# A change to a kernel

A Trainium2 kernel in raw Bass. Each change is traced through the code before it is run; then its result is given, and at the end why.

## The inputs

From the reference program:

~~~python
D_MODEL = 1024
BATCH = 1
SEQ = 256
DEPTH = 2
GRID_W = 64
CTX_LEN = 256
EPS = 1e-6
FOURIER_HEADS = 4
FOURIER_HEAD_DIM = D_MODEL // 8
FOURIER_WIDTH = FOURIER_HEADS * FOURIER_HEAD_DIM
HEAD_DIM = 64
N_Q_HEADS = (D_MODEL // 2) // HEAD_DIM
N_KV_HEADS = 2
GQA_GROUP = N_Q_HEADS // N_KV_HEADS
ATTN_WIDTH = N_Q_HEADS * HEAD_DIM
KV_WIDTH = N_KV_HEADS * HEAD_DIM
Q_END = FOURIER_WIDTH + ATTN_WIDTH
IN_WIDTH = Q_END + 2 * KV_WIDTH
MIX_WIDTH = FOURIER_WIDTH + ATTN_WIDTH
WINDOW = 128
BLOCK = 128
ROPE_THETA = 10000.0
POOL_WINDOWS = (2, 4, 8, 16)
POOL_GROUP = D_MODEL // len(POOL_WINDOWS)
FFN_HIDDEN = ((-(-8 * D_MODEL // 3)) + 255) // 256 * 256
N_EVEN = (DEPTH + 1) // 2
N_ODD = DEPTH // 2
DEPTH_2 = 1
DN_HEADS = 8
DN_HEAD_DIM = 128
DN_W = DN_HEADS * DN_HEAD_DIM
DN_CONV = 4
DN_CHUNK = 64
NSA_HEADS = 16
NSA_GROUPS = 4
NSA_REP = NSA_HEADS // NSA_GROUPS
NSA_HEAD_DIM = 64
NSA_W = NSA_HEADS * NSA_HEAD_DIM
NSA_KV_W = NSA_GROUPS * NSA_HEAD_DIM
NEG = -1e30
def setup_inputs(seed=0):
    out = dict(first_inputs(seed))
    for name, value in second_inputs(seed + 1).items():
        if name != "x":
            out[name + "_2"] = value
    return out
def setup_inputs(seed=0):
    import zlib
    import numpy as np
    out = dict(_drawn_inputs(seed))
    spreads = {}
    factors = {'ctx': 2.927,
     'norm_mix_g': 3.026,
     'attn_sink': 64.0,
     'norm_mix_2': 4.391,
     'dn_out_norm_2': 8.0,
     'nsa_q_norm_2': 8.0,
     'nsa_k_norm_cmp_2': 200.0,
     'nsa_k_norm_slc_2': 92.262,
     'nsa_k_norm_win_2': 34.4,
     'cmp_pos_k_2': 8.0,
     'cmp_pos_v_2': 29.736,
     'norm_mlp_2': 12.586}
    for name, (base, spread) in spreads.items():
        noise = np.random.default_rng([zlib.crc32(name.encode()), seed]).standard_normal(out[name].shape)
        drawn = base * np.exp(spread * noise) if base else spread * noise
        out[name] = __import__('jax').numpy.asarray(drawn.astype(out[name].dtype))
    for name, factor in factors.items():
        out[name] = (out[name] * factor).astype(out[name].dtype)
    return out
~~~

## The kernel

This version passes the check below. Parts that the changes do not touch are left out, as marked.

~~~python
from contextlib import ExitStack
import numpy as np
import concourse.bass as bass
from concourse import mybir
F32 = mybir.dt.float32
F32R = mybir.dt.float32r
ALU = mybir.AluOpType
ACT = mybir.ActivationFunctionType
AX = mybir.AxisListType.X
D = 1024
T = 256
KT = 8
EPS = 1e-6
NH0 = 22
NH2 = 32
# ... lines 16 to 40 left out
    for layer in range(2):
# ... lines 42 to 87 left out
NCON = []
# ... lines 89 to 96 left out
class Mark:
# ... lines 98 to 101 left out
    def up(self, *steps):
        self.n += 1
        for s in steps:
            assert self.value.setdefault(s, self.n) == self.n, s
        return self.sem, 1
# ... lines 107 to 110 left out
    def at(self, *step):
        step = step[0] if len(step) == 1 else step
        return self.sem, self.value[step] if self.counted else 0
# ... lines 114 to 116 left out
    def wait_ge(self, sem, value):
        if self.seen.get(id(sem), 0) < value:
            self.seen[id(sem)] = value
            self.eng.wait_ge(sem, value)
# ... lines 121 to 129 left out
    def take(self, *until):
        i = self.n % self.count
        self.n += 1
        before, self.until[i] = self.until[i], until
        return i, before
class Flow:
# ... lines 136 to 175 left out
    def take(self, name, ahead=AHEAD):
        n = self.unit
        c, o, size = UNITS[n]
        assert PLAN[c][0] == name, (name, PLAN[c])
        if o == 0:
            assert c == self.chunk, (name, c, self.chunk)
            self.chunk += 1
        self.unit += 1
        new = self.split_to(n)
        for k in range(n + 1, min(n + ahead + 1, len(UNITS))):
            if k >= self.split:
                if self.uheld[k % NUNIT] or not self.may_load(UNITS[k][0]):
                    break
                new += self.split_to(k)
        self.fetch()
        return n, new
    def done(self, n):
        self.uheld[n % NUNIT] = False
# ... lines 194 to 229 left out
def program(nc, a):
    ctx = ExitStack()
    with ctx:
        area = [ctx]
        def sb(name, shape, dt=F32):
            return area[-1].enter_context(nc.sbuf_tensor("sb_" + name, shape, dt))
        def sem(name):
            return ctx.enter_context(nc.semaphore(name))
# ... lines 238 to 242 left out
        RG, RO, RA = (0, 1, 2), (3, 7), (4, 5, 6)
# ... lines 244 to 253 left out
        con = [sb("con0", [128, NCON[0]]), None, None]
        h = sb("h", [128, KT, T])
        xh = sb("xh", [128, KT, T], F32R)
        xl = sb("xl", [128, KT, T], F32R)
        sq = sb("sq", [128, KT, T])
# ... lines 259 to 273 left out
        con[1] = sb("con1", [128, NCON[1]])
# ... lines 275 to 283 left out
        xch = sb("xch", [128, KT, T], F32R)
        xcl = sb("xcl", [128, KT, T], F32R)
# ... lines 286 to 300 left out
        con[2] = sb("con2", [128, NCON[2]])
# ... lines 302 to 356 left out
        hh2 = sb("hh2", [128, NH2, T], F32R)
        hl2 = sb("hl2", [128, NH2, T], F32R)
        close()
        def K(name, lo=0, hi=None):
            i, s, e = CON[name]
            return con[i][:, s + lo:(e if hi is None else s + hi)]
        def C(name, lo=0, hi=None):
            s, e = COLS[name]
            return col[:, s + lo:(e if hi is None else s + hi)]
# ... lines 366 to 376 left out
        def unit_of(n):
            c, o, size = UNITS[n]
            return chunk(c)[:, o:o + size], whi[:, n % NUNIT, 0:size], wlo[:, n % NUNIT, 0:size]
        def lo_done(n):
            return lo_dve.at(n)
        ones, ident = K("ones"), K("ident")
# ... lines 383 to 393 left out
        Wl = flat(sq[:, 0:4, :]).rearrange("p (n c) -> p n c", n=16)
        us = qk[:, 0:8, :].rearrange("p h (t d) -> p h t d", t=2)
# ... lines 396 to 403 left out
        def ps_of(step):
            return bank[bank_of.get(step, 0)]
        def ta_of(step):
            return tmp[:, act_tmp.get(step, 0), :]
        def tv_of(step):
            return tmp[:, 3 + dve_tmp.get(step, 0), :]
        def tensor_program(te):
            P, F = Waiter(te), Flow()
            turn, until_of = {}, {}
            def take(of, step, *until):
                b = of[turn.get(of, 0) % len(of)]
                turn[of] = turn.get(of, 0) + 1
                for mark, s in until_of.get(b, ()):
                    P.wait_ge(*mark.at(s))
                until_of[b] = until
                bank_of[step] = b
                return bank[b]
            def mm3(out, wh, wl, rh, rl, start, stop, skip=False):
                te.matmul(out, wh, rh, start=start, stop=False, skip_group_check=skip)
                te.matmul(out, wh, rl, start=False, stop=False, skip_group_check=skip)
                return te.matmul(out, wl, rh, start=False, stop=stop, skip_group_check=skip)
            def product(n, rh, rl, ready, out):
                _, hi, lo = unit_of(n)
                P.wait_ge(*lo_done(n))
                for k in range(KT):
                    P.wait_ge(*dve.at(ready, k))
                    c = slice(k * 128, (k + 1) * 128)
                    end = mm3(out, hi[:, c], lo[:, c], rh[:, k, :], rl[:, k, :], k == 0, k == KT - 1)
                F.done(n)
                return end
            def column_sums(out, src, c, ones_):
                for t in range(2):
                    end = te.matmul(out(t), src[:, c + t * 128:c + (t + 1) * 128], ones_, start=True, stop=True)
                return end
            def mean_square(norm, k):
                if k == 0:
                    for t in range(2):
                        take(RA, ("ms", norm, t), (act, ("sd", norm)))
                P.wait_ge(*act.at("sq", norm, k))
                for t in range(2):
# ... lines 444 to 465 stand in the diff
                F.used(F.raw("adaT0"))
                c = F.raw("ada0")
                w = chunk(c)
                P.wait_ge(*landed(c))
                P.wait_ge(*act.at("csil"))
                for k in (2 * i, 2 * i + 1):
                    for e in range(2):
                        o = (k % 2) * 1024 + e * 512
                        end = te.matmul(ps_of(("row", e))[0:2, :], csil[:, k, :], w[:, o:o + 512], start=k == 0, stop=k == KT - 1)
                end.then_inc(*pe.up(("ada0", i)))
                F.used(c)
                if i == 1:
                    P.wait_ge(s_con0, 16)
                    for k in range(KT):
                        mean_square("mix0", k)
            ps = take(RA, "shift", (dve, "shift"))
            P.wait_ge(*act.at("row", 1))
            for j in range(8):
                end = te.transpose(ps[:, 2 * j:2 * j + 2], fTrow[:, j * 128:(j + 1) * 128], ident[0:2, 0:2])
            end.then_inc(*pe.up("shift"))
            for k in range(KT):
                mean_square("ctx", k)
            spread("mix0")
            def rotate(n):
                P.wait_ge(*act.at("qraw", n))
                P.wait_ge(s_con1, 16)
                ps = take(RA, ("rot", n), (dve, ("rotated", n)))
# ... lines 493 to 504 stand in the diff
                    spread("ctx")
            rotate(3)
            for j in range(4):
                u, _ = F.take("mixin")
                ps = take(RG, ("f", j), (act, ("f", j)))
                product(u, xh, xl, "mix0", ps[:, 0:T]).then_inc(*pe.up(("f", j), ("unit", u)))
                if j % 2:
                    F.used(F.raw("adaT0"))
            u, _ = F.take("mixin")
            ps = take(RG, ("q", 4), (act, ("qraw", 4)))
            product(u, xh, xl, "mix0", ps[:, 0:T]).then_inc(*pe.up(("q", 4)))
            ps = take(RG, "kc", (act, "kc"))
            product(u, xch, xcl, "ctx", ps[:, 0:T]).then_inc(*pe.up("kc", ("unit", u)))
            rotate(4)
            u, _ = F.take("mixin")
            _, hi, lo = unit_of(u)
            P.wait_ge(*lo_done(u))
            for e, (rh, rl) in enumerate(((xh, xl), (xch, xcl))):
                for t in range(2):
                    ps = take(RG, ("v", e, t), (act, ("v", e, t)))
                    q = slice(t * 128, (t + 1) * 128)
                    for k in range(KT):
                        c = slice(k * 128, (k + 1) * 128)
                        end = mm3(ps[:, 0:128], rh[:, k, q], rl[:, k, q], hi[:, c], lo[:, c], k == 0, k == KT - 1)
                    end.then_inc(*pe.up(("v", e, t), ("unit", u)) if (e, t) == (1, 1) else pe.up(("v", e, t)))
            F.done(u)
            def scores0(i):
                j, t = PAIRS0[i]
                two = [take(RA if i < 4 else RAS, ("s", i, u), (dve, ("smax", i, u))) for u in range(2)]
# ... lines 534 to 536 left out
                for part in range(2):
                    for u in range(2):
                        p = slice(64 * u, 64 * u + 64)
                        end = te.matmul(two[u][:, part * T:(part + 1) * T], qT[p, j, t * 128:(t + 1) * 128], kT[p, part, :], start=True, stop=True)
                end.then_inc(*pe.up(("s", i)))
            def turn0(i):
                for u in range(2):
                    P.wait_ge(*pool.at("dg0", i))
                    ps = take(RA if i < 2 else RAS, ("pt", i, u), (act, ("pt", i, u)))
# ... lines 546 to 548 left out
            def values0(i):
# ... lines 550 to 554 left out
                for k in range(4):
                    for u in range(2):
                        o = ps_of(("o", j))[64 * u:64 * u + 64, t * 128:(t + 1) * 128]
                        end = te.matmul(o, v0[:, k // 2, k % 2, 64 * u:64 * u + 64], PTs[:, i % 2, u, k * 128:(k + 1) * 128],
                                        start=k == 0, stop=k == 3, skip_group_check=True)
                end.then_inc(*pe.up(("pv", i)))
            def fourier_features(hd, w):
                for t in range(2):
                    ps = take(RG, ("g", hd, t), (act, ("g", hd, t)))
                    P.wait_ge(*act.at("f", hd))
                    te.matmul(ps[:, 0:T], fT[:, hd, t * 128:(t + 1) * 128], w[:, 0:T], start=True, stop=True).then_inc(*pe.up(("g", hd, t)))
            def fourier_tokens(hd, w):
                ps = take(RG, ("fo", hd), (dve, ("a", hd)))
# ... lines 568 to 579 left out
                    scores0(i)
                if 0 <= i - 2 < N0:
                    turn0(i - 2)
                if 0 <= i - 1 < 4:
                    fourier_tokens(i - 1, w)
                    if i == 4:
                        F.used(c_dft)
                if i < 4:
                    fourier_features(i, w)
                if 0 <= i - 3 < N0:
                    values0(i - 3)
                if 2 <= i < 10:
                    F.used(F.raw("adaT0"))
            for j in range(8):
                u, _ = F.take("mixout")
                ps = take(RG, ("mo", j), (dve, ("h", "ffn0", j)))
                product(u, ah, al, "a", ps[:, 0:T]).then_inc(*pe.up(("mo", j), ("unit", u)))
            mean_square_rest("ffn0")
            pe.note("layer0")
            spread("ffn0")
            def swiglu(layer, norm, after):
                F.past(EXTRA[2][0])
                later = iter(ADA_LATER[layer])
                def ada_later():
                    of, _ = next(later)
# ... lines 605 to 611 stand in the diff
                        ada_later()
                pe.note(("x", norm))
                n = 0
                for j in range(8):
                    ps = take(RG, ("down", layer, j), (dve, ("h", after, j)))
                    for k in range(NH0):
                        if n % 8 == 0:
                            u, _ = F.take(f"w2_{layer}")
                            _, hi, lo = unit_of(u)
                            P.wait_ge(*lo_done(u))
                        P.wait_ge(*dve.at("hid", layer, k))
                        c = slice((n % 8) * 128, (n % 8 + 1) * 128)
                        end = mm3(ps[:, 0:T], hi[:, c], lo[:, c], hh[:, k, :], hl[:, k, :], k == 0, k == NH0 - 1)
                        steps = [("unit", u)] * (n % 8 == 7) + [("down", layer, j)] * (k == NH0 - 1)
                        if steps:
                            end.then_inc(*pe.up(*steps))
                        if n % 8 == 7:
                            F.done(u)
                            if n % 16 == 15 and ADA_DOWN[layer](n // 16):
                                ada_later()
                        n += 1
                mean_square_rest(after)
                pe.note(("hid", layer))
                spread(after)
            swiglu(0, "ffn0", "mix1")
            for g in range(4):
                if g % 2 == 0:
                    u, _ = F.take("poolw", 1)
                    _, hi, lo = unit_of(u)
                    P.wait_ge(*lo_done(u))
                for t in range(2):
                    ps = take(RG, ("z", g, t), (act, ("z", g, t)))
                    q = slice(t * 128, (t + 1) * 128)
                    for c in range(2):
                        P.wait_ge(*dve.at("mix1", 2 * g + c))
                        o = (g % 2) * 512 + c * T
                        end = mm3(ps[:, 0:T], xh[:, 2 * g + c, q], xl[:, 2 * g + c, q], hi[:, o:o + T], lo[:, o:o + T], c == 0, c == 1)
                    end.then_inc(*pe.up(("z", g, t), ("unit", u)) if g % 2 and t else pe.up(("z", g, t)))
                if g % 2:
                    F.done(u)
# ... lines 652 to 655 left out
            for j in range(8):
                ps = take(RG, ("pool", j), (dve, ("h", "ffn1", j)))
# ... lines 658 to 668 left out
            for k in range(KT):
# ... lines 670 to 672 left out
            _, hi, lo = unit_of(u)
            P.wait_ge(*lo_done(u))
            for t in range(2):
                ps = take(RG, ("gt", t), (dve, ("gt", t)))
                q = slice(t * 128, (t + 1) * 128)
                for k in range(KT):
                    P.wait_ge(*dve.at("mix2", k))
                    c = slice(k * 64, (k + 1) * 64)
                    end = mm3(ps[:, 0:64], xh[:, k, q], xl[:, k, q], hi[:, c], lo[:, c], k == 0, k == KT - 1)
                end.then_inc(*pe.up(("gt", t), ("unit", u)) if t else pe.up(("gt", t)))
            F.done(u)
            def f1_squares(j):
                ps = take(RA, ("hs", j), (act, ("hsd", j)))
                hs = ps[:, 0:8].rearrange("p (t c) -> p t c", t=2)
                for e in range(2):
                    P.wait_ge(*act.at("f1sq", j - 1 + e))
                    end = column_sums(lambda t: hs[:, t, 2 * e:2 * e + 2], sq[:, (j - 1 + e) % 4, :], 0, heads2)
                end.then_inc(*pe.up(("hs", j)))
            def f1_spread(j):
                ps = take(RA, ("hb", j), (dve, ("nq", j)))
                P.wait_ge(*dve.at("hrs", j))
                for e in range(2):
                    for t in range(2):
                        o = e * T + t * 128
                        for u, p in enumerate(HALVES):
                            c = 2 * e + u
                            end = te.matmul(ps[p, o:o + 128], columns(hdev[:, j // 2 % 2, t, c:c + 1], 64), ident, start=True, stop=True)
                end.then_inc(*pe.up(("hb", j)))
            def f1(j):
                u, _ = F.take("f1")
                ps = take(RG, ("f1", j), (act, ("f1", j)))
                product(u, xh, xl, "mix2", ps[:, 0:T]).then_inc(*pe.up(("f1", j), ("unit", u)))
# ... lines 705 to 710 left out
            def hidden(e):
                ps = take(RO, ("hidden", e), (act, ("hidden", e)))
                P.wait_ge(*dve.at("blocks", e))
                for half in range(2):
# ... lines 715 to 717 left out
                    for l in range(16):
                        ll = 16 * half + l
                        p = HALVES[ll % 2]
                        end = te.matmul(ps[p, 0:128], bk[:, ll, :], w[:, l * 128:(l + 1) * 128], start=ll < 2, stop=ll >= 30, skip_group_check=True)
                    end.then_inc(*pe.up(("cw1", 2 * e + half)))
                    F.used(c)
            def compressed(e):
                ps = take(RA, ("hidT", e), (dve, ("hidT", e)))
# ... lines 726 to 728 left out
            def compressed2(e):
                P.wait_ge(*dve.at("gelu", e))
                if e == 0:
                    ps = take(RA, "kcmp", (dve, "kcn"))
                    te.matmul(ps[:, 0:60], C("w2k"), hx[:, 1, :], start=True, stop=True).then_inc(*pe.up("kcmp"))
                    ps = take(RA, "kcsq", (dve, "kcvar"))
                    P.wait_ge(*act.at("kcsq"))
                    te.matmul(ps[:, 0:60], blk, hx[:, 2, :], start=True, stop=True).then_inc(*pe.up("kcsq"))
                else:
                    ps = take(RA, "vcmp", (dve, "vcx"))
# ... lines 739 to 742 left out
            def cmp_scores(t):
                two = [take((RA, RO)[t], ("cs", t, u), (dve, ("cs", t, u))) for u in range(2)]
# ... lines 745 to 751 left out
            def cmp_turn(t):
                P.wait_ge(*dve.at("pc", t))
                ps = take(RA, ("ptc", t), (act, ("ptc", t)))
                for g in range(4):
                    end = te.transpose(ps[:, g * 128:(g + 1) * 128], pcs[:, t, 4 * g:4 * g + 4, :].rearrange("p r c -> p (r c)"), ident)
                end.then_inc(*pe.up(("ptc", t)))
            def ns_scores(i):
                aa, r, e = PAIRS2[i]
                n = aa * 4 + r
                two = [take((RO, RA, RAS)[min(i, 2)], ("ns", i, u), (dve, ("nsmax", i, u))) for u in range(2)]
                P.wait_ge(*dve.at("nq", n))
                P.wait_ge(*dve.at("nq", 8 + 2 * e + aa))
                for lo, hi, keys in ((0, 128, 128), (128, 384, T)):
                    for u in range(2):
                        p = slice(64 * u, 64 * u + 64)
                        q = nq[p, n, 0:128] if lo == 0 else nq[p, n, 128:T]
                        end = te.matmul(two[u][:, lo:hi], q, ksw[p, 2 * e + aa, 0:keys], start=True, stop=True)
# ... lines 769 to 797 left out
            def values2(e):
                two = [take(RG, ("vsw", e, t), (act, ("vsw", e, t))) for t in range(2)]
                for k in range(KT):
                    if k % 4 == 0:
                        u, _ = F.take("tm1")
                        _, hi, lo = unit_of(u)
                        P.wait_ge(*lo_done(u))
# ... lines 805 to 808 left out
                    if k % 4 == 3:
                        end.then_inc(*pe.up(("unit", u), ("vsw", e)) if k == 7 else pe.up(("unit", u)))
# ... lines 811 to 842 left out
            def f2_later(s):
# ... lines 844 to 846 left out
                if j < 16 and j % 2:
                    ps = take(RAS, ("qks", j), (dve, ("qkv", j)))
                    for e in range(2):
                        P.wait_ge(*act.at("qksq", j - 1 + e))
                        end = column_sums(lambda t: ps[:, 2 * t + e:2 * t + e + 1], sq[:, j % 8 - 1 + e, :], 0, ones[:, 0:1])
                    end.then_inc(*pe.up(("qks", j)))
                if j >= 16:
                    P.wait_ge(*dve.at("conv", j))
                    ps = take(RAS, ("vt", j), (act, ("vt", j)))
                    for t in range(2):
                        end = te.transpose(ps[:, t * 128:(t + 1) * 128], sq[:, j % 8, t * 128:(t + 1) * 128], ident)
                    end.then_inc(*pe.up(("vt", j)))
            step = 2
            for s, j in enumerate(F2):
                if STEPS2[s]:
                    attn_head(step)
                u, _ = F.take("f2")
                ps = take(RGS, ("f2", j), (dve, ("f2", j)))
                product(u, xh, xl, "mix2", ps[:, 0:T]).then_inc(*pe.up(("f2", j), ("unit", u)))
                f2_later(s)
                if STEPS2[s]:
                    attn_tail(step)
                    step += 1
# ... lines 870 to 872 left out
            def fill_z(j):
                u, _ = F.take("f3")
                ps = take(RO, ("zz", j), (dve, ("zz", j)))
                product(u, xh, xl, "mix2", ps[:, 0:T]).then_inc(*pe.up(("zz", j), ("unit", u)))
            def gated(name, j, rh, rl, ready, of):
                ps = take(of, (name, j), (dve, (name, j)))
                u, _ = F.take(name)
                product(u, xh, xl, "mix2", ps[:, 0:T]).then_inc(*pe.up((name, j, 0), ("unit", u)))
                u, _ = F.take(name)
                product(u, rh, rl, ready, ps[:, T:2 * T]).then_inc(*pe.up((name, j, 1), ("unit", u)))
            fillers = iter(range(16))
            def fill(n=1):
                for _ in range(n):
                    j = next(fillers)
# ... lines 887 to 890 left out
            def decay(hd):
                ps = take(RA, ("decay", hd), (act, ("decay", hd)))
                P.wait_ge(*dve.at("rg", hd))
                r = rg[:, hd % 2, :]
                te.matmul(ps[:, 0:T], K("mgt"), r[:, 0:T], start=True, stop=False, skip_group_check=True)
                te.matmul(ps[:, 128:T], ones, r[:, T:384], start=False, stop=True, skip_group_check=True)
                te.matmul(ps[:, T:384], K("mgt"), r[:, T:384], start=True, stop=True, skip_group_check=True).then_inc(*pe.up(("decay", hd)))
            def products(hd):
                kT_, qT_ = qk[:, 8 + hd, :], qk[:, hd, :]
                P.wait_ge(*dve.at("conv", 7))
                ps = take(RG, ("qkp", hd), (dve, ("Mq", hd)))
                te.matmul(ps[:, 0:T], kT_[:, 0:128], qT_, start=True, stop=True)
                te.matmul(ps[:, T:384], kT_[:, 128:T], qT_[:, 128:T], start=True, stop=True).then_inc(*pe.up(("qkp", hd)))
                ps = take(RG, ("kkp", hd), (dve, ("W", hd)))
# ... lines 905 to 913 left out
            def level_first(n):
                P.wait_ge(*pool.at("mask", 0, n))
                ps = take(RA, ("first", n), (dve, ("X", 0, n)))
                for c in range(4):
                    for p in HALVES:
                        end = te.matmul(ps[p, c * 64:(c + 1) * 64], Wl[p, 4 * n + c, :], ident[p, p], start=True, stop=True)
                end.then_inc(*pe.up(("first", n)))
            def level_up(lv, n):
                ps = take(RA, ("lup", lv, n), (act, ("M", lv, n)))
# ... lines 923 to 932 left out
            def level_down(lv, n):
                P.wait_ge(*act.at("M", lv, n))
                P.wait_ge(*dve.at("Y", lv - 1, n))
                ps = take(RG, ("ldown", lv, n), (dve, ("Y", lv, n)))
                if lv < 6:
                    for c in range(4):
                        m = slice(c * 64, (c + 1) * 64)
                        for p in HALVES if lv < 5 else HALVES[0:1]:
                            te.matmul(ps[p, m], XY[p, n, 1, c, :], Msb[p, n, m], start=True, stop=True)
                    for c in range(4):
                        m = slice(c * 64, (c + 1) * 64)
                        for p in HALVES:
                            end = te.matmul(ps[p, T + c * 64:T + (c + 1) * 64], Msb[p, n, m], XY[p, n, 1, c, :], start=True, stop=True)
                else:
                    for c in range(4):
                        m = slice(c * 64, (c + 1) * 64)
# ... lines 949 to 959 left out
            for t in range(2):
                for g in range(2):
                    ps = take(RA, ("u", t, g), (dve, ("u", t, g)))
# ... lines 963 to 972 left out
                if t == 0:
                    for g in range(2):
                        ps = take(RA, ("wu", g), (dve, ("v2", g)))
                        P.wait_ge(*dve.at("u", 0, g))
                        for c in range(4):
                            hd = 4 * g + c
                            end = te.matmul(ps[:, c * 128:(c + 1) * 128], Wc[:, hd, :], us[:, hd, 0, :], start=True, stop=True)
                        end.then_inc(*pe.up(("wu", g)))
                    fill()
            for p2 in range(4):
                ps = take(RG, ("od", p2), (dve, ("od", p2)))
                for e in range(2):
# ... lines 985 to 987 left out
                    te.matmul(ps[:, e * T:(e + 1) * T], us[:, hd, 0, :], Mq[:, hd, 0:T], start=True, stop=False, skip_group_check=True)
                    end = te.matmul(ps[:, e * T + 128:(e + 1) * T], us[:, hd, 1, :], Mq[:, hd, T:384], start=False, stop=True, skip_group_check=True)
                end.then_inc(*pe.up(("od", p2)))
                if p2 == 0:
                    sums = take(RO, "odss", (dve, "odvar"))[:, 0:16].rearrange("p (t n) -> p t n", t=2)
                P.wait_ge(*act.at("odsq", p2))
                for e in range(2):
                    hd = 2 * p2 + e
                    end = column_sums(lambda t: sums[:, t, hd:hd + 1], sq3[:, p2 % 3, :], e * T, ones[:, 0:1])
                end.then_inc(*pe.up(("odss", p2)))
            pe.note("delta")
            fill()
            for p2 in range(4):
                fill((1, 1, 2, 2)[p2])
                ps = take(RA, ("odb", p2), (dve, ("on2", p2)))
                P.wait_ge(*dve.at("odrs"))
                for e in range(2):
                    for t in range(2):
                        o = e * T + t * 128
                        end = te.matmul(ps[:, o:o + 128], columns(odev[:, t, 2 * p2 + e:2 * p2 + e + 1]), ident, start=True, stop=True)
                end.then_inc(*pe.up(("odb", p2)))
            for j in range(8):
                gated("gd", j, odh, odl, "od_", RG)
            pe.note(("x", "mix2"))
            for j in range(8):
                u, _ = F.take("wout2")
                ps = take(RG, ("res", j), (dve, ("h", "mlp2", j)))
                product(u, mxh, mxl, "mx", ps[:, 0:T]).then_inc(*pe.up(("res", j), ("unit", u)))
            mean_square_rest("mlp2")
# ... lines 1017 to 1023 stand in the diff
            n = 0
            for j in range(8):
                ps = take(RG, ("mdown", j), (dve, ("out", j)))
                for k in range(NH2):
                    if n % 8 == 0:
                        u, _ = F.take("down")
                        _, hi, lo = unit_of(u)
                        P.wait_ge(*lo_done(u))
                    P.wait_ge(*dve.at("mhid", k))
                    c = slice((n % 8) * 128, (n % 8 + 1) * 128)
                    end = mm3(ps[:, 0:T], hi[:, c], lo[:, c], hh2[:, k, :], hl2[:, k, :], k == 0, k == NH2 - 1)
                    if n % 8 == 7:
                        end.then_inc(*pe.up(("unit", u), ("mdown", j)) if k == NH2 - 1 else pe.up(("unit", u)))
                        F.done(u)
                    n += 1
            assert F.chunk == len(PLAN) and F.unit == len(UNITS)
        def scalar_program(sc):
            A, F = Waiter(sc), Flow()
            temps = Turns(3)
            def temp(step, *until):
                i, before = temps.take(*until)
                for mark, s in before:
                    A.wait_ge(*mark.at(s))
                act_tmp[step] = i
                return tmp[:, i, :]
            def split(units):
                for n in units:
                    x, hi, _ = unit_of(n)
                    A.wait_ge(*landed(UNITS[n][0]))
                    if n >= NUNIT:
                        A.wait_ge(*pe.at("unit", n - NUNIT))
                    sc.activation(hi, x, ACT.Copy).then_inc(*hi_done.up(n))
            def weights(name, ahead=AHEAD):
                n, new = F.take(name, ahead)
                split(new)
                F.done(n)
            def square(norm, k, src, landed_, free):
                if k == 0:
                    A.wait_ge(s_con0, 16)
                    sc.activation(warm[:, :], ones[:, 0:1], ACT.Sqrt).then_inc(*act.up())
# ... lines 1064 to 1066 left out
                sc.activation(sq[:, k, :], src[:, k, :], ACT.Square).then_inc(*act.up(("sq", norm, k)))
            def deviation(norm):
                d = dev[:, NORMS.index(norm), :]
                A.wait_ge(*pe.at("ms", norm))
                if norm in ("mix0", "ctx", "mix2"):
# ... lines 1072 to 1075 left out
            def upper(norm, shift, hi, free=None):
                if free:
                    A.wait_ge(*pe.at(free))
                for k in range(KT):
                    A.wait_ge(*dve.at("r", norm, k))
                    r = tv_of((norm, k))
                    if shift is not None:
                        sc.activation(hi[:, k, :], r, ACT.Identity, bias=shift[:, k:k + 1]).then_inc(*act.up(("xh", norm, k)))
                    else:
                        sc.activation(hi[:, k, :], r, ACT.Copy).then_inc(*act.up(("xh", norm, k)))
            sc.dma_start(col[:, :], a["cols"]).then_inc(s_col, 16)
            sc.dma_start(con[0][:, :], a["con0"]).then_inc(s_con0, 16)
# ... lines 1088 to 1092 left out
            for i in range(4):
                F.used(F.raw("adaT0"))
                F.used(F.raw("ada0"))
                if i == 1:
                    for k in range(KT):
                        square("mix0", k, h, (s_x, 16), None)
                    deviation("mix0")
# ... lines 1100 to 1102 left out
            for k in range(KT):
                square("ctx", k, ctxr, (s_ctx, 16), ("ms", "mix0"))
            split(F.split_to(0))
            upper("mix0", mods[:, 0, 0:8], xh)
            split(F.split_to(2))
            deviation("ctx")
            def turned_raw(n):
                A.wait_ge(*pe.at("q", n))
                sc.activation(temp(("qraw", n), (dve, ("rotated", n)), (dve, ("q", n))), ps_of(("q", n))[:, 0:T], ACT.Copy).then_inc(*act.up(("qraw", n)))
            for n in range(4):
                weights("mixin")
# ... lines 1114 to 1116 left out
            upper("ctx", cmod[:, 0:8], xch)
            for j in range(4):
                weights("mixin")
# ... lines 1120 to 1123 left out
            weights("mixin")
# ... lines 1125 to 1127 left out
            weights("mixin")
# ... lines 1129 to 1133 left out
            for i in range(N0 + 3):
# ... lines 1135 to 1151 left out
                if 0 <= i - 2 < N0:
                    if i - 2 < 2:
                        A.wait_ge(*dve.at("ctx", 7))
# ... lines 1155 to 1166 left out
            for j in range(8):
                weights("mixout")
                square("ffn0", j, h, dve.at("h", "ffn0", j), ("ms", "ctx"))
            act.note("layer0")
            def swiglu(layer, norm, after, free):
                F.past(EXTRA[2][0])
                deviation(norm)
                upper(norm, mods[:, layer, 24:32], xh, free)
                later = iter(ADA_LATER[layer])
                def ada_later():
                    of, _ = next(later)
# ... lines 1178 to 1184 left out
                for j in range(NH0):
                    weights(f"w13_{layer}")
                    weights(f"w13_{layer}")
# ... lines 1188 to 1225 left out
            sc.dma_start(con[2][:, :], a["con2"]).then_inc(s_con2, 16)
# ... lines 1227 to 1242 left out
            def f1(j):
# ... lines 1244 to 1257 left out
                sc.activation(sq[:, j % 4, :], ps, ACT.Square).then_inc(*act.up(("f1sq", j)))
# ... lines 1259 to 1334 left out
            def f2_later(s):
# ... lines 1336 to 1346 left out
                if 0 <= s - 1 < 24:
# ... lines 1348 to 1351 left out
                    if j < 16:
# ... lines 1353 to 1355 left out
                        sc.activation(sq[:, j % 8, :], src, ACT.Square).then_inc(*act.up(("qksq", j)))
            step = 2
# ... lines 1358 to 1451 left out
            for j in range(NH2):
# ... lines 1453 to 1455 left out
                A.wait_ge(*pe.at("mup", j))
                sc.activation(temp(("relu", j), (dve, ("mhid", j))), ps_of(("mup", j))[:, 0:T], ACT.Relu).then_inc(*act.up(("mup", j)))
# ... lines 1458 to 1464 left out
        def vector_program(ve):
# ... lines 1466 to 1473 left out
            def split(units):
                for n in units:
                    x, hi, lo = unit_of(n)
                    V.wait_ge(*hi_done.at(n))
                    ve.tensor_tensor(lo, x, hi.bitcast(F32), ALU.subtract).then_inc(*lo_dve.up(n))
# ... lines 1479 to 1486 left out
            def apply(norm, src, scale, shift, hi, lo):
# ... lines 1488 to 1490 left out
                for k in range(KT + 1):
                    if k < KT:
                        ve.scalar_tensor_tensor(temp((norm, k), (norm, k)), src[:, k, :], scale[:, k:k + 1], r,
                                                ALU.mult, ALU.mult).then_inc(*dve.up(("r", norm, k), *[("used", norm)] * (k == KT - 1)))
                    if k > 0:
                        V.wait_ge(*act.at("xh", norm, k - 1))
                        x, y = tv_of((norm, k - 1)), hi[:, k - 1, :].bitcast(F32)
                        if shift is not None:
                            ve.scalar_tensor_tensor(lo[:, k - 1, :], x, shift[:, k - 1:k], y, ALU.add, ALU.subtract).then_inc(*dve.up((norm, k - 1)))
                        else:
                            ve.tensor_tensor(lo[:, k - 1, :], x, y, ALU.subtract).then_inc(*dve.up((norm, k - 1)))
# ... lines 1502 to 1514 left out
            def residual(norm, j, step, gate):
                V.wait_ge(*pe.at(step, j) if isinstance(step, str) else pe.at(*step, j))
# ... lines 1517 to 1590 left out
            def lower0(j, step):
                V.wait_ge(*act.at("ah", j))
                ve.tensor_tensor(al[:, j, :], ps_of(step)[:, 0:T], ah[:, j, :].bitcast(F32), ALU.subtract).then_inc(*dve.up(("a", j)))
# ... lines 1594 to 1636 left out
                    ve.tensor_tensor(r, r, ps_of(("up", layer, j))[:, T:2 * T], ALU.mult).then_inc(*dve.up(("prod", layer, j)))
# ... lines 1638 to 1658 left out
            ve.tensor_tensor(gcol[:, :], mods[:, 1, 16:24], C("ps"), ALU.mult).then_inc(*dve.up("gcol"))
# ... lines 1660 to 1673 left out
            for k in range(KT):
                ve.scalar_tensor_tensor(h[:, k, :], h[:, k, :], C("fg")[:, k:k + 1], ps_of(("spread", "fin"))[:, 0:T],
                                        ALU.mult, ALU.mult).then_inc(*dve.up(("h", "mix2", k), *[("used", "fin")] * (k == KT - 1)))
# ... lines 1677 to 1905 left out
            step = 2
# ... lines 1907 to 2051 left out
            for j in range(NH2):
# ... lines 2053 to 2056 left out
                V.wait_ge(*act.at("mup", j))
# ... lines 2058 to 2064 left out
        def gpsimd_program(gp):
# ... lines 2066 to 2070 left out
            def sums(norm):
                for k in range(1, KT - 1):
                    G.wait_ge(*act.at("sq", norm, k))
                    if k > 1:
                        G.wait_ge(*pool.at("sum", norm, k - 1))
                    gp.tensor_tensor(sq[:, 0, :], sq[:, 0, :], sq[:, k, :], ALU.add).then_inc(*pool.up(("sum", norm, k)))
            for i in range(N0):
                total = st[:, 64 + 2 * i:66 + 2 * i].unsqueeze(2).to_broadcast([128, 2, 128])
                G.wait_ge(*dve.at("w", i))
                if i == 0:
                    G.wait_ge(*dve.at("ctx", 7))
                if i > 1:
                    G.wait_ge(*pe.at("pt", i - 2, 1))
                gp.tensor_tensor(dg0[:, i % 2, :, :], ident.unsqueeze(1).to_broadcast([128, 2, 128]), total, ALU.mult).then_inc(*pool.up(("dg0", i)))
# ... lines 2085 to 2092 left out
            for i in range(N2):
# ... lines 2094 to 2097 left out
                gp.tensor_tensor(dg2[:, i % 2, :, :], ident.unsqueeze(1).to_broadcast([128, 4, 128]), x, ALU.mult).then_inc(*pool.up(("dg2", i)))
# ... lines 2099 to 2126 left out
        def sync_program(sp):
            S = Waiter(sp)
            def consumed(c):
                name, i, _, split = PLAN[c]
                if split:
                    S.wait_ge(*lo_done(LAST_UNIT[c]))
# ... lines 2133 to 2153 left out
            for c in range(len(PLAN)):
                if c == 8:
                    sp.dma_start(ctxr[:, :, :], a["ctxT"]).then_inc(s_ctx, 16)
                if c == 13:
                    sp.dma_start(con[1][:, :], a["con1"]).then_inc(s_con1, 16)
# ... lines 2159 to 2162 left out
        for walk, _ in engines:
# ... lines 2164 to 2240 left out
    end = np.arange(15) * 16 + 31
# ... lines 2242 to 2264 left out
def pool_tables():
    out = np.zeros((4, 128, 2, 256), np.float32)
    t = np.arange(256)
    for g, w in enumerate((2, 4, 8, 16)):
        lo, hi = np.clip(t - w // 2, 0, 256), np.clip(t + w // 2, 0, 256)
# ... lines 2270 to 2292 left out
    cut = lambda s, n: w[:, s:s + n]
# ... lines 2294 to 2354 left out
~~~

## The check

Each version is built for the chip and then run in the instruction-level simulator with its race detector on. The run must end, and the outputs must be finite and agree with the reference within bounds. A version can fail by a data race, a semaphore race, a deadlock, NaN or inf, wrong values, a read of memory that it has not written, or a refusal by the build. The simulator fills memory that was never written with NaN and refuses most reads of bytes that still belong to an earlier tile.

## Change 1, to the kernel above

~~~diff
--- before.py
+++ after.py
@@ -444,22 +444,49 @@
                     end = te.matmul(ps_of(("ms", norm, t))[:, t:t + 1], sq[:, k, t * 128:(t + 1) * 128], ones[:, 0:1], start=k == 0, stop=k == KT - 1)
                 if k == KT - 1:
                     end.then_inc(*pe.up(("ms", norm)))
+            idles = iter(range(100))
+            def idle(n):
+                for _ in range(n):
+                    ps = take(RA, ("idle", next(idles)))
+                    te.matmul(ps[:, 0:T], ident, con[0][:, 0:T], start=True, stop=True)
             def mean_square_rest(norm):
                 ps = take(RA, ("ms", norm, 0), (act, ("sd", norm)))
                 bank_of[("ms", norm, 1)] = bank_of[("ms", norm, 0)]
                 P.wait_ge(*pool.at("sum", norm, KT - 2))
                 for t in range(2):
-                    q = slice(t * 128, (t + 1) * 128)
-                    te.matmul(ps[:, t:t + 1], sq[:, 0, q], ones[:, 0:1], start=True, stop=False)
-                    P.wait_ge(*act.at("sq", norm, KT - 1))
-                    end = te.matmul(ps[:, t:t + 1], sq[:, KT - 1, q], ones[:, 0:1], start=False, stop=True)
+                    te.matmul(ps[:, t:t + 1], sq[:, 0, t * 128:(t + 1) * 128], ones[:, 0:1], start=t == 0, stop=False, skip_group_check=True)
+                idle(2)
+                P.wait_ge(*act.at("sq", norm, KT - 1))
+                for t in range(2):
+                    end = te.matmul(ps[:, t:t + 1], sq[:, KT - 1, t * 128:(t + 1) * 128], ones[:, 0:1], start=False, stop=True, skip_group_check=True)
                 end.then_inc(*pe.up(("ms", norm)))
             def spread(norm):
                 ps = take(RO, ("spread", norm), (dve, ("used", norm)))
+                idle(2)
                 P.wait_ge(*dve.at("rs", norm))
                 for t in range(2):
                     end = te.matmul(ps[:, t * 128:(t + 1) * 128], columns(dev[:, NORMS.index(norm), t:t + 1]), ident, start=True, stop=True)
                 end.then_inc(*pe.up(("spread", norm)))
+                idle(2)
+            def opening(name, norm, outs, steps):
+                us = [F.take(name)[0] for _ in outs]
+                for u in us:
+                    P.wait_ge(*lo_done(u))
+                for k in range(KT):
+                    c = slice(k * 128, (k + 1) * 128)
+                    P.wait_ge(*act.at("xh", norm, k))
+                    for u, (out, clear) in zip(us, outs):
+                        _, hi, lo = unit_of(u)
+                        te.matmul(out, hi[:, c], xh[:, k, :], start=clear and k == 0, stop=False, skip_group_check=True)
+                        te.matmul(out, lo[:, c], xh[:, k, :], start=False, stop=False, skip_group_check=True)
+                    P.wait_ge(*dve.at(norm, k))
+                    for u, (out, _), step in zip(us, outs, steps):
+                        _, hi, _ = unit_of(u)
+                        end = te.matmul(out, hi[:, c], xl[:, k, :], start=False, stop=k == KT - 1, skip_group_check=True)
+                        if k == KT - 1:
+                            end.then_inc(*pe.up(step, ("unit", u)))
+                for u in us:
+                    F.done(u)
             for e in range(2):
                 take(RG, ("row", e), (act, ("row", e)))
             for i in range(4):
@@ -493,12 +520,14 @@
                 te.matmul(ps[:, 0:T], K("rot"), ta_of(("qraw", n)), start=True, stop=True).then_inc(*pe.up(("rot", n)))
             F.split_to(0)
             F.split_to(2)
-            for n in range(4):
-                u, _ = F.take("mixin")
-                ps = take(RG, ("q", n), (act, ("qraw", n)))
-                product(u, xh, xl, "mix0", ps[:, 0:T]).then_inc(*pe.up(("q", n), ("unit", u)))
-                if n > 0:
-                    rotate(n - 1)
+            q01 = [take(RG, ("q", n), (act, ("qraw", n)))[:, 0:T] for n in range(2)]
+            opening("mixin", "mix0", [(ps, True) for ps in q01], [("q", n) for n in range(2)])
+            for n in range(1, 4):
+                if n > 1:
+                    u, _ = F.take("mixin")
+                    ps = take(RG, ("q", n), (act, ("qraw", n)))
+                    product(u, xh, xl, "mix0", ps[:, 0:T]).then_inc(*pe.up(("q", n), ("unit", u)))
+                rotate(n - 1)
                 if n % 2:
                     F.used(F.raw("adaT0"))
                 if n == 1:
@@ -605,7 +634,9 @@
                     F.used(F.raw(f"adaT{of}"))
                 for j in range(NH0):
                     ps = take(RG, ("up", layer, j), (dve, ("prod", layer, j)))
-                    for e in range(2):
+                    if j == 0:
+                        opening(f"w13_{layer}", norm, [(ps[:, 0:T], True), (ps[:, T:2 * T], False)], [("up", layer, 0, e) for e in range(2)])
+                    for e in range(2 if j else 0):
                         u, _ = F.take(f"w13_{layer}")
                         product(u, xh, xl, norm, ps[:, e * T:(e + 1) * T]).then_inc(*pe.up(("up", layer, j, e), ("unit", u)))
                     if ADA_UP[layer](j):
@@ -1017,7 +1048,9 @@
             pe.note("block2")
             spread("mlp2")
             F.past(len(PLAN))
-            for j in range(NH2):
+            up01 = [take(RG, ("mup", j), (act, ("mup", j)))[:, 0:T] for j in range(2)]
+            opening("up", "mlp2", [(ps, True) for ps in up01], [("mup", j) for j in range(2)])
+            for j in range(2, NH2):
                 u, _ = F.take("up")
                 ps = take(RG, ("mup", j), (act, ("mup", j)))
                 product(u, xh, xl, "mlp2", ps[:, 0:T]).then_inc(*pe.up(("mup", j), ("unit", u)))
~~~

### Trace

1. The hunks, in order.
 - `idle(n)` is new. It takes a bank of `RA = (4, 5, 6)` with an empty `until` and writes `ps[:, 0:T]` from `ident` and `con[0][:, 0:T]`.
 - `mean_square_rest` now starts only t = 0 with `start=True`, runs `idle(2)`, and then does the two closing matmuls.
 - `spread` runs `idle(2)` after its take of `RO` and again after its increment.
 - `opening` is new. It takes one unit per output, waits `lo_done`, and interleaves three matmuls per k per output.
 - The `mixin` loop opens q0 and q1 together on two `RG` banks.
 - `swiglu` opens j = 0 as two halves of one bank.
 - `mup` opens j = 0 and 1 together on two `RG` banks.

2. Operands of `idle`. They are SBUF fp32 `ident` and 256 columns of `con0`, and the output is 256 fp32 columns, 1 KiB of a 2 KiB bank. The first `idle` runs in `spread("mix0")`, after `P.wait_ge(s_con0, 16)` at `i == 1`. The width `NCON[0]` is left out, so the 256-column slice cannot be confirmed; nothing printed contradicts it.

3. What a take by `idle` waits for. `take` runs `for mark, s in until_of.get(b, ()): P.wait_ge(*mark.at(s))` before it hands out bank b. An idle matmul therefore waits for whoever last owned its bank to be read out. This protects live data, since a result still needed cannot be overwritten. It also means that a filler can block the tensor queue on a step of another engine. Does any such step itself depend on a tensor instruction issued after the filler? Each use has to be placed in the rotation of `RA`.

4. Rotation of `RA` up to the first `spread`. The counter `turn[RA]` starts at 0; the `row` takes use `RG`.
 - At `i == 1`, `mean_square("mix0", 0)` takes turns 0 and 1: banks 4 and 5, released by `(act, ("sd", "mix0"))`.
 - `take(RA, "shift", (dve, "shift"))` is turn 2: bank 6.
 - `mean_square("ctx", 0)` takes turns 3 and 4: banks 4 and 5, after waiting for `sd mix0`. Both are now released by `(act, ("sd", "ctx"))`.
 - `spread("mix0")` follows. It takes `RO`, then calls `idle(2)`: turn 5 is bank 6, turn 6 is bank 4.

5. The first idle, bank 6, waits for `(dve, "shift")`. The tensor engine has already incremented `"shift"` from its transposes. The printed lines do not show the vector engine's read of it, but nothing printed ties that read to the spread, so no fault is claimed here.

6. The second idle, bank 4, waits for `act.at(("sd", "ctx"))`. Could an earlier wait already cover it? The largest earlier wait on the `act` mark is for `("sq", "ctx", 7)`, inside `mean_square("ctx", 7)`. The scalar program issues that square before `deviation("ctx")`, so its count is lower and `Waiter.wait_ge` emits a real wait.

7. Where the scalar engine reaches `sd ctx`. The printed order is the ctx squares, then `split(F.split_to(0))`, `upper("mix0", mods[:, 0, 0:8], xh)`, `split(F.split_to(2))`, and `deviation("ctx")`. Each trip of `upper` does `A.wait_ge(*dve.at("r", norm, k))` with norm `mix0`. That step is the vector instruction in `apply` that multiplies by `r` and raises `("r", norm, k)`, and at k = 7 also `("used", norm)`.

8. What `r mix0` needs. The lines that bind `r` in `apply`, 1488 to 1490, are left out. The printed ones still settle its source: the spread bank is taken with release `(dve, ("used", norm))`, and that step belongs to this very instruction, so the instruction reads the spread bank. The `fin` loop has the same form with `ps_of(("spread", "fin"))[:, 0:T]` written out. A correct read of that bank follows `pe.up(("spread", "mix0"))`, and that increment sits in `spread`, below `idle(2)`.

9. The ring, written out:
 - tensor: second idle waits for act `sd ctx`, and the spread matmuls stand behind it in the same stream;
 - scalar: `upper("mix0")`, k = 0, waits for dve `r mix0 0`, and `deviation("ctx")` stands behind it;
 - vector: `r mix0 0` waits for pe `spread mix0`.
 The Trainium skill's architecture page says each engine has its own instruction stream and that they synchronise only through semaphores. A wait at the head of a stream holds what follows, so none of the three moves. No alternative order exists, since these are static streams. In the old text `spread("mix0")` took only from `RO`, so it never touched a bank awaiting `sd ctx`.

10. Does the matter depend on the two columns of ctx? Turn 6 is exactly bank 4 whatever the timing, and turns 3 and 4 leave both 4 and 5 with the same release. Every schedule meets it.

11. `mean_square_rest`. It takes bank b and its two idles take the other two members of `RA`, so the open sum is not touched. The t = 0 matmul with `start=True` clears the bank's bits, and column 1 then overwrites on clear bits. As the Trainium skill's PSUM page has it, a matmul without `first_mm` overwrites where the bit is clear and adds where it is set, so both columns sum rightly. This closes.

12. `opening` on separate banks. Each output is started at k == 0 and the three products per k match `mm3`; `xh` is awaited through `act.at("xh", norm, k)` and `xl` through `dve.at(norm, k)`. In `swiglu` the second half has `clear` False. The first half's `start=True` matmul on the same bank runs before it at k = 0 and clears all its bits, so the second half's first write overwrites. The values agree.

13. Two units held at once in `opening`: `F.take` is called twice before `F.done`, while the scalar side takes and releases one at a time. Lines of `Flow` that bear on this are left out, so it stays open; it lies after the stop found above.

14. Weighing. The ring of step 9 comes early, at the first `spread`, before any `mixin` product, and follows from fixed rotation and fixed program order. No value or race fault precedes it. The forecast is that tensor, scalar and vector engines wait on one another for ever.

Verdict before the run: it deadlocks (chance of passing: 3 in 100).

### Result

The version deadlocked.

~~~text
DeadlockException: Deadlock detected!
simulate(): machine quiescent with 39 timeline(s) still parked — deadlock:
  core 0 I-10485: parked on SemWait { wait: SyncWait { sync_type: semaphore, id: 102, ant_name: Some("s_dve"), wait_mode: sem_ge_imm, wait_value: Some(22), wait_reg: None }, receive_overhead_ns: 8 }
  core 0 I-12399: parked on SemWait { wait: SyncWait { sync_type: semaphore, id: 100, ant_name: Some("s_pe"), wait_mode: sem_ge_imm, wait_value: Some(8), wait_reg: None }, receive_overhead_ns: 11 }
  core 0 I-14807: parked on SemWait { wait: SyncWait { sync_type: semaphore, id: 102, ant_name: Some("s_dve"), wait_mode: sem_ge_imm, wait_value: Some(83), wait_reg: None }, receive_overhead_ns: 35 }
[cut]
~~~

## Trying a fix

Step 9 found it. The `s_pe` 8 of I-12399 is ("spread", "mix0"): four `ada0`, two `ms` and "shift" make seven before it. The `s_dve` 22 and 83 cannot be counted; the list is cut. Every `idle` has the same slip: it should need no new bank.

~~~diff
--- before.py
+++ after.py
@@ -445,9 +445,7 @@
                 if k == KT - 1:
                     end.then_inc(*pe.up(("ms", norm)))
-            idles = iter(range(100))
-            def idle(n):
+            def idle(n, out, start=True):
                 for _ in range(n):
-                    ps = take(RA, ("idle", next(idles)))
-                    te.matmul(ps[:, 0:T], ident, con[0][:, 0:T], start=True, stop=True)
+                    te.matmul(out, ident, con[0][:, 0:T], start=start, stop=True, skip_group_check=True)
             def mean_square_rest(norm):
                 ps = take(RA, ("ms", norm, 0), (act, ("sd", norm)))
@@ -456,5 +454,5 @@
                 for t in range(2):
                     te.matmul(ps[:, t:t + 1], sq[:, 0, t * 128:(t + 1) * 128], ones[:, 0:1], start=t == 0, stop=False, skip_group_check=True)
-                idle(2)
+                idle(2, ps[:, T:2 * T], False)
                 P.wait_ge(*act.at("sq", norm, KT - 1))
                 for t in range(2):
@@ -463,11 +461,11 @@
             def spread(norm):
                 ps = take(RO, ("spread", norm), (dve, ("used", norm)))
-                idle(2)
+                idle(2, ps[:, 0:T])
                 P.wait_ge(*dve.at("rs", norm))
                 for t in range(2):
                     end = te.matmul(ps[:, t * 128:(t + 1) * 128], columns(dev[:, NORMS.index(norm), t:t + 1]), ident, start=True, stop=True)
                 end.then_inc(*pe.up(("spread", norm)))
-                idle(2)
             def opening(name, norm, outs, steps):
+                idle(2, outs[0][0])
                 us = [F.take(name)[0] for _ in outs]
                 for u in us:
~~~

Fillers now write banks their caller already owns, so they add no wait and `RA` rotates as in the passing kernel. In `spread` and `opening` a later `start=True` overwrites them; in `mean_square_rest` they use other columns with `start=False`, which keeps the sum's bits. Fillers after `spread` move into `opening`, so spreads without one lose theirs. The risks are the two units held in `opening` and a simulator objection to filler writes; both look smaller than the ring removed. Chance of passing: 80 in 100.

The patched version passed the check.

The run confirms that the ring is gone with both `mixin` units opened together; the patched version was not run on a chip. It cures the fault: no filler takes a bank. It gives up the fillers after spreads without an `opening`, such as "ctx". "Every `idle` has the same slip" is too wide: those after `pe.up(("spread", norm))` hold back no matmul of their own spread, and no run tested them alone.

## Why change 1 failed

The deciding rule is in the code: `take` waits for the bank's last release, and the streams are static, so that release must not need a later tensor increment. Before the change `spread` took only from `RO`, so its matmuls did not stand behind a wait for `sd ctx`. The Trainium skill's architecture page has engines meet only through semaphores, so a chip would hang too.

The trace in hindsight. Steps 4 to 9 decided it, and they hold. The turns recount to banks 6 and 4, and the message's `s_pe` value agrees with the link that step 8 had to infer with the binding of `r` left out, though the message does not name the engine that waits, and the tensor engine's wait for `sd ctx` is not among its printed lines. Step 5 rested on left-out lines; the printed waits do not settle when "shift" is read, and the ring stands either way. Step 2's doubt about `NCON[0]` and step 13's doubt about two held units are answered in the simulator by the patched version, which keeps the 256-column slice of `con[0]` and every `opening`, the `mixin` one included. No second fault showed.

To carry over. When filler matmuls take banks from a shared rotation, count which bank each gets and which step releases it, then check that this step does not need a tensor increment placed behind the filler.
